# A change to a kernel

A Trainium2 kernel in raw Bass. Each change is traced through the code before it is run; then its result is given, and at the end why.

## The inputs

From the reference program:

~~~python
D_MODEL = 1024
BATCH = 1
SEQ = 256
DEPTH = 1
PLE_DIM = 256
HEAD_DIM = 64
D_MIX = D_MODEL
SB_HEADS = D_MIX // 2 // HEAD_DIM
RET_HEADS = D_MIX // 2 // HEAD_DIM
SB_WIDTH = SB_HEADS * HEAD_DIM
RET_WIDTH = RET_HEADS * HEAD_DIM
D_IN = 3 * SB_WIDTH + 4 * RET_WIDTH
Q_BLOCK = 128
RET_CHUNK = 128
ROPE_BASE = 10000.0
N_EXPERTS = 32
TOP_K = 4
D_EXPERT = D_MODEL
SWIGLU_LIMIT = 7.0
SWIGLU_ALPHA = 1.702
MOE_BLOCK = 128
EPS = 1e-6
DEPTH_2 = 2
CHUNK = 64
N_MIXERS = 2
N_LAYERS_A = (DEPTH_2 + 1) // 2
N_LAYERS_B = DEPTH_2 // 2
SGU_BLOCK = 128
SGU_WIDTH = 2 * D_MODEL
SGU_GROUPS = 16
SGU_GROUP_DIM = SGU_WIDTH // SGU_GROUPS
RWKV_HEAD_DIM = 64
RWKV_HEADS = D_MODEL // RWKV_HEAD_DIM
DECAY_LORA = 64
AAA_LORA = 64
MV_LORA = 32
GATE_LORA = 128
FFN_HIDDEN = 4 * D_MODEL
RMS_EPS = 1e-6
LN_EPS = 1e-5
GN_EPS = 64e-5
_drawn_inputs = setup_inputs
def setup_inputs(seed=0):
    out = dict(first_inputs(seed))
    for name, value in second_inputs(seed + 1).items():
        if name != "x":
            out[name + "_2"] = value
    return out
def setup_inputs(seed=0):
    import zlib
    import numpy as np
    out = dict(_drawn_inputs(seed))
    spreads = {}
    factors = {'sb_q_gain': 3.634,
     'sb_k_gain': 2.885,
     'b_up_gate': 5.627,
     'b_down': 6.476,
     'g_ple_norm': 8.0,
     'sgu_b_in_2': 6.988,
     'sgu_ln_g_2': 5.258,
     'sgu_ln_b_2': 8.0,
     'rwkv_w_lora_a_2': 8.0,
     'rwkv_w_lora_b_2': 8.0,
     'rwkv_a0_2': 7.311,
     'rwkv_k_k_2': 29.043,
     'rwkv_k_a_2': 5.419,
     'rwkv_ln_g_2': 6.317,
     'rwkv_ln_b_2': 28.106}
    for name, (base, spread) in spreads.items():
        noise = np.random.default_rng([zlib.crc32(name.encode()), seed]).standard_normal(out[name].shape)
        drawn = base * np.exp(spread * noise) if base else spread * noise
        out[name] = __import__('jax').numpy.asarray(drawn.astype(out[name].dtype))
    for name, factor in factors.items():
        out[name] = (out[name] * factor).astype(out[name].dtype)
    return out
~~~

## The kernel

This version passes the check below. Parts that the changes do not touch are left out, as marked.

~~~python
from contextlib import ExitStack
import numpy as np
import concourse.bass as bass
from concourse import mybir
F32 = mybir.dt.float32
F32R = mybir.dt.float32r
BF16 = mybir.dt.bfloat16
I32 = mybir.dt.int32
U32 = mybir.dt.uint32
ALU = mybir.AluOpType
ACT = mybir.ActivationFunctionType
AX = mybir.AxisListType
P = 128
T = 256
TC = T // P
D = 1024
KC = D // P
BANK = 512
HD = 64
HEADS = 8
PAIRS = HEADS // 2
HW = HEADS * HD
PLE = 256
EXPERTS = 32
TOPK = 4
CAP = 64
MAX_EXTRA = T * TOPK // (CAP + 1) + 1
# ... lines 28 to 33 stand in the diff
LIST = 192
LIMIT = 7.0
ALPHA = 1.702
EPS = 1e-6
SGU = 2048
GROUPS = 16
FF = 4096
RH = 16
CH = 64
GN_EPS = 64e-5
LN_EPS = 1e-5
MIX_R, MIX_K, MIX_V, MIX_W, MIX_A, MIX_G = range(6)
COLS = {}
for _name, _n in (("g_mix", 8), ("sb_q", 1), ("sb_k", 1), ("g_ffn", 8), ("g_ffn_rows", 8), ("g_ple", 8), ("n_mix0", 8), ("n_mix1", 8), ("n_ffn0", 8),
                  ("n_ffn1", 8), ("b_u", 16), ("mu", 48), ("w0", 8), ("a0", 8), ("k_k", 8), ("k_a", 8),
                  ("r_k", 8)):
    COLS[_name] = sum(_n for _, _n in COLS.values()), _n
NCOLS = sum(_n for _, _n in COLS.values())
ROWS = {}
for _name, _n in (("ret_q", HD), ("ret_k", HD), ("gn_g", HW), ("gn_b", HW),
# ... lines 54 to 60 left out
        self.sem, self.n = sem, 0
# ... lines 62 to 65 left out
class Core:
    def __init__(self, nc, dram, out, ctx):
# ... lines 68 to 73 left out
        self.x = ctx.enter_context(nc.sbuf_tensor("x", [P, TC, D], F32))
        with ExitStack() as rounded:
            self.xT_r = rounded.enter_context(nc.sbuf_tensor("xT_r", [P, KC, T], F32R))
        self.xT = ctx.enter_context(nc.sbuf_tensor("xT", [P, KC, T], F32))
        self.ident = ctx.enter_context(nc.sbuf_tensor("ident", [P, P], F32))
        self.cols = ctx.enter_context(nc.sbuf_tensor("cols", [P, NCOLS], F32))
        self.diag = ctx.enter_context(nc.sbuf_tensor("diag", [P, TC, P], F32))
        self.stat = ctx.enter_context(nc.sbuf_tensor("stat", [P, 8], F32))
        self.banks = ctx.enter_context(nc.psum_tensor("banks", [P, 8, BANK], F32))
        self.dve_chain = Chain(ctx.enter_context(nc.semaphore("dve_chain")))
        self.act_chain = Chain(ctx.enter_context(nc.semaphore("act_chain")))
        self.root = ctx.enter_context(nc.sbuf_tensor("root", [P, 2, RH], F32))
# ... lines 86 to 93 left out
            chain(dve, v.tensor_tensor(t, t, var, ALU.mult))
            chain(dve, v.scalar_tensor_tensor(y if step < 2 else var, t, 1.5, y, ALU.add, ALU.mult))
    def open_experts(self):
        self.experts = es = ExitStack()
        def sb(name, shape, dt=F32):
            return es.enter_context(self.nc.sbuf_tensor(name, shape, dt))
        def sem(name):
            self.expert_semaphores.append(self.nc.alloc_semaphore(name))
            return self.expert_semaphores[-1]
        self.expert_semaphores = []
        self.front = sb("front", [P, FRONT * SLOT])
        self.w_router = sb("w_router_sb", [P, KC, EXPERTS])
        self.b_router = sb("b_router_sb", [P, EXPERTS])
        self.upto = sb("upto", [P, P])
        self.number = sb("number", [P, BLOCKS * 2 * CAP])
        self.expert_no = sb("expert_no", [P, EXPERTS])
        self.extra_col = sb("extra_col", [P, 3])
        self.work_list = sb("work_list", [1, LIST], I32)
        self.y = sb("e_y", [P, BANK])
        self.router_in, self.r_const_in, self.list_in, self.b_down_in = (sem(n) for n in (
# ... lines 114 to 121 stand in the diff
    def load_down(self, sp, e, h, slot=None, landed=None):
        sp.dma_start(slot or self.slot(DOWN_SLOT[h]), self.dram["w_down"][bass.ds(e * (2 * P) + h * P, P), :]).then_inc(
            landed or self.down_in[h], 16)
    def load_expert_tables(self, sp):
        d = self.dram
        sp.dma_start(self.w_router[:, :, :], d["w_router"].rearrange("(k p) n -> p k n", p=P)).then_inc(
            self.router_in, 16)
        sp.dma_start(self.b_router[:, :], rows_to_all(self.row("b_router"))).then_inc(self.router_in, 16)
        for tile, name in ((self.upto, "upto"), (self.number, "number"), (self.expert_no, "expert_no"),
                           (self.extra_col, "extra_col")):
            sp.dma_start(tile[:, :], d[name]).then_inc(self.r_const_in, 16)
        for h in range(2):
            sp.dma_start(self.y[CAP * h:CAP * h + EXPERTS, :], d["b_down"][:, h * BANK:(h + 1) * BANK]).then_inc(
                self.b_down_in, 16)
        sp.dma_start(self.work_list[:, :], d["work_list"]).then_inc(self.list_in, 16)
    def open_ring(self, es, slots):
        self.ring = es.enter_context(self.nc.sbuf_tensor(f"ring_{self.stage}", [P, slots * 4096], F32))
    def semaphore(self, name):
        self.stage_semaphores.append(self.nc.alloc_semaphore(f"{name}_{self.stage}"))
        return self.stage_semaphores[-1]
# ... lines 142 to 149 left out
        at = COLS[name][0] + c
        return self.cols[:, at:at + n]
    def row(self, name):
        at, n = ROWS[name]
# ... lines 154 to 156 left out
class Norm:
# ... lines 158 to 205 left out
    def dve_low(self, dve, low, high):
        c = self.core
        for k in range(KC):
            dve.wait_ge(self.by_act, k // 2 * 2 + 2)
            c.nc.vector.scalar_tensor_tensor(low[:, k, :], self._bank(k // 2)[:, (k % 2) * T:(k % 2 + 1) * T],
                                             c.col(self.gain, k), high[:, k, :], ALU.mult,
                                             ALU.subtract).then_inc(self.by_dve, 1)
# ... lines 213 to 217 left out
class Turn:
# ... lines 219 to 239 left out
    def dve_low(self, dve, low, high, k):
        c = self.core
        dve.wait_ge(self.high_done, k // 2 * 2 + 2)
        c.nc.vector.scalar_tensor_tensor(low[:, k, :], self._half_bank(k), c.col(self.gain, k), high[:, k, :], ALU.mult,
                                         ALU.subtract).then_inc(self.low_done, 1)
# ... lines 245 to 258 left out
        ins = nc.tensor.matmul(out, lhs[i], rhs[i], start=start and i == 0, stop=stop and i == n - 1)
    return ins
def mixer_stage(c):
    nc, d = c.nc, c.dram
    SEGS = 7
    SB_Q, SB_K, SB_V, R_Q, R_K, R_V, R_G = range(SEGS)
    ORDER = (SB_Q, SB_K, R_Q, R_K, SB_V, R_V, R_G)
    DIAG = 2 * P + P
    SCALE = HD ** -0.5
    c.next_embedding = EmbeddingWeights(c)
    with ExitStack() as under:
        w_part = [under.enter_context(nc.sbuf_tensor(f"m_w_{n}", [P, KC, BANK], F32R)) for n in ("hi", "lo")]
        x_part = [under.enter_context(nc.sbuf_tensor(f"m_x_{n}", [P, KC, T], F32R)) for n in ("hi", "lo")]
    c.open_experts()
    w_in = d["w_in"].rearrange("(k p) n -> p k n", p=P)
    w_out_rows = d["w_out"].rearrange("(k p) n -> p k n", p=P)
    with ExitStack() as es:
        def sb(name, shape, dt=F32):
            return es.enter_context(nc.sbuf_tensor(f"m_{name}", shape, dt))
        def sem(name):
# ... lines 279 to 287 stand in the diff
        val = sb("val", [P, 2, TC, HW])
        gate = sb("gate", [P, TC, HW])
        squares = sb("squares", [P, TC, HW])
        qkT = c.slot(3).rearrange("p (a i t) -> p a i t", a=4, i=PAIRS)
        decay = sb("decay", [P, HEADS, DIAG])
        angle = sb("angle", [P, 2, TC, HD // 2])
        reduced = sb("reduced", [P, 2, TC, HD // 2])
        table = sb("table", [P, 2, 4, TC, HD // 2])
        sufsum = sb("sufsum", [P, P])
        allneg = sb("allneg", [P, P])
        soft, positive = (c.slot(i)[:, 0:HEADS * DIAG].rearrange("p (h n) -> p h n", h=HEADS) for i in (4, 5))
        rope = [c.slot(4 + i // 2)[:, HEADS * DIAG + i % 2 * BANK:HEADS * DIAG + (i % 2 + 1) * BANK].rearrange(
            "p (c h d) -> p c h d", c=TC, h=HEADS) for i in range(4)]
        ssum = sb("ssum", [P, TC, HEADS])
        gains = sb("gains", [P, 2, HD])
        gain_col = sb("gain_col", [P, 2])
        gn_g = sb("gn_g", [P, HW])
        gn_b = sb("gn_b", [P, HW])
        pos_i = sb("pos_i", [P, TC], I32)
        pos = sb("pos", [P, TC])
        inv_freq = sb("inv_freq", [P, HD // 2])
        turns = sb("turns", [P, TC, HD // 2])
        warm = sb("warm", [P, 1])
        sincos = sb("sincos", [P, 2, TC, HD // 2])
        mean = sb("mean", [P, TC, HEADS])
        out_hi = sb("out_hi", [P, 4, D], F32R)
        scored = qk[:, 0:2, :, :].rearrange("p a c n -> p (a c n)")[:, 0:4 * DIAG].rearrange(
            "p (s i n) -> p s i n", s=2, i=2)
# ... lines 316 to 322 stand in the diff
        rstd, eps_sq = c.stat[:, 0:TC], c.stat[:, TC:2 * TC]
        x_in = [sem(f"x_in{h}") for h in range(2)]
        ident_in, cols_in, small_in, pos_in, freq_in, const_in = (sem(n) for n in (
            "ident_in", "cols_in", "small_in", "pos_in", "freq_in", "const_in"))
        w_piece = [sem(f"w_piece{i}") for i in range(4)]
        w_seg = [sem(f"w_seg{s}") for s in range(SEGS)]
        w_out_in = [sem(f"w_out_in{s}") for s in range(2)]
        turned, x_high, x_low = sem("turned"), sem("x_high"), sem("x_low")
        w_high, w_used = sem("w_high"), sem("w_used")
        w_low = [sem(f"w_low_{by}") for by in ("dve", "pool")]
        rstd_ready, angles_done, sines_done, tables_done = (sem(n) for n in (
            "rstd_ready", "angles_done", "sines_done", "tables_done"))
        allneg_done = sem("allneg_done")
        squared, squares_read, scaled, roped = (sem(n) for n in ("squared", "squares_read", "scaled", "roped"))
        sb_turned, r_turned = sem("sb_turned"), sem("r_turned")
        took_act, took_dve = sem("took_act"), sem("took_dve")
        z_done, z_read, small_exp, ln_done, soft_done, soft_masked = (sem(n) for n in (
            "z_done", "z_read", "small_exp", "ln_done", "soft_done", "soft_masked"))
        arg_done, exp_done, w_masked, y_done, y_taken = (sem(n) for n in (
            "arg_done", "exp_done", "w_masked", "y_done", "y_taken"))
# ... lines 343 to 345 left out
        y_high, y_low, out_high, yb_low = sem("y_high"), sem("y_low"), sem("out_high"), sem("yb_low")
        out_low_dve, out_low_pool = sem("out_low_dve"), sem("out_low_pool")
        r_squared, yb_done, yb_turned, yb_taken, mixed = (sem(n) for n in (
            "r_squared", "yb_done", "yb_turned", "yb_taken", "mixed"))
        X_B, TURN_B, Z_B, Y_B, R_B, BACK_B = 4, 0, 0, 2, 2, 4
        OUT_B = (6, 0)
# ... lines 352 to 357 left out
        with nc.Block() as block:
            @block.sync
            def _(sp):
# ... lines 361 to 366 left out
                def load(at):
                    s = ORDER[at]
                    sp.dma_start(raw[:, at % 2, :, :], w_in[:, :, s * HW:(s + 1) * HW]).then_inc(w_seg[at], 16)
                for i in range(4):
                    s = ORDER[0]
                    sp.dma_start(raw[:, 0, 2 * i:2 * i + 2, :], w_in[:, 2 * i:2 * i + 2, s * HW:(s + 1) * HW]).then_inc(
# ... lines 373 to 377 left out
                sp.dma_start(gn_b[:, :], rows_to_all(c.row("gn_b"))).then_inc(small_in, 16)
                sp.dma_start(sufsum[:, :], d["sufsum"]).then_inc(const_in, 16)
                sp.dma_start(decay[:, :, :], d["decay"].rearrange("p (h n) -> p h n", h=HEADS)).then_inc(const_in, 16)
                for at in range(2, SEGS):
                    for low in w_low:
                        sp.wait_ge(low, (at - 1) * KC // 2)
                    load(at)
                for i in range(2):
                    for low in w_low:
                        sp.wait_ge(low, (SEGS - 1 + i) * KC // 2)
                    sp.dma_start(w_out[i], w_out_rows[:, 4 * i:4 * i + 4, :]).then_inc(w_out_in[i], 16)
                c.load_expert_tables(sp)
                sp.wait_ge(soft_done, PAIRS)
                sp.wait_ge(roped, 2)
                c.load_up(sp, 0, 0)
                sp.wait_ge(arg_done, PAIRS)
                c.load_up(sp, 0, 1)
                sp.wait_ge(w_used, SEGS * KC)
                c.load_up(sp, 0, 2)
                c.load_up(sp, 0, 3)
# ... lines 398 to 403 stand in the diff
                def step(at, k):
                    pe.wait_ge(w_low[k % 2], (at * KC + k) // 2 + 1)
                    for tc in range(TC):
                        for n, (a, b) in enumerate(THREE):
                            ins = nc.tensor.matmul(
                                c.banks[:, proj(at, tc), :], x_part[a][:, k, tc * P:(tc + 1) * P],
                                w_part[b][:, k, :], start=k == 0 and n == 0, stop=k == KC - 1 and n == 2)
                    ins.then_inc(w_used, 1)
                def turn_heads(first, done):
                    for a in range(2):
                        for g in range(2):
                            for i in range(2):
                                p = 2 * g + i
                                for tc in range(TC):
                                    ins = nc.tensor.transpose(
                                        c.banks[:, TURN_B + 2 * a + g, i * T + tc * P:i * T + (tc + 1) * P],
                                        qk[:, first + a, tc, p * P:(p + 1) * P], c.ident[:, :])
                            ins.then_inc(done, 1)
                def scores(bank, keys, queries, p, stop):
                    for cols, rows in ((slice(0, T), slice(0, P)), (slice(T, DIAG), slice(P, T))):
# ... lines 424 to 513 left out
                pe.wait_ge(z_read, PAIRS)
# ... lines 515 to 519 left out
                        if k >= 3:
                            values(k // 2 - 1)
                    step(5, k)
                values(PAIRS - 1)
                pe.wait_ge(roped, 2)
                pe.wait_ge(exp_done, PAIRS)
                pe.wait_ge(y_taken, PAIRS)
                turn_heads(2, r_turned)
                for k in range(KC):
                    if k == 1:
                        pe.wait_ge(took_act, 4)
                        pe.wait_ge(took_dve, 4)
                    if k % 2:
                        retention_scores(k // 2)
                        if k >= 3:
                            retention_values(k // 2 - 1)
                    step(6, k)
                retention_values(PAIRS - 1)
                def project(tc, i, n, terms):
                    for term in terms:
# ... lines 540 to 546 stand in the diff
                def turn_back(tc):
                    pe.wait_ge(yb_done, tc + 1)
                    for p in range(PAIRS):
                        ins = nc.tensor.transpose(c.banks[:, BACK_B + tc, p * P:(p + 1) * P],
                                                  yb[:, tc, p * P:(p + 1) * P], c.ident[:, :])
                    ins.then_inc(yb_turned, 1)
                pe.wait_ge(v_taken, 4)
                pe.wait_ge(y_low, 1)
                pe.wait_ge(out_low_dve, 3)
                pe.wait_ge(out_low_pool, 1)
                project(0, 0, 0, range(3))
                project(0, 0, 1, range(3))
                project(1, 0, 0, range(3))
                project(1, 0, 1, range(2))
                pe.wait_ge(opened, TC)
                turn_back(0)
                project(1, 0, 1, [2])
                turn_back(1)
                pe.wait_ge(out_low_dve, 4)
                pe.wait_ge(out_low_pool, 4)
                for tc in range(TC):
                    pe.wait_ge(yb_taken, tc + 1)
                    project(tc, 1, 0, range(2))
                    pe.wait_ge(yb_low, tc + 1)
                    project(tc, 1, 0, [2]).then_inc(mixed, 1)
                    project(tc, 1, 1, range(3)).then_inc(mixed, 1)
            def out_low_part(eng, vec, i, k, nth, done):
                eng.wait_ge(out_high, nth)
                vec.tensor_tensor(out_part[i][1][:, k, :], w_out[i][:, k, :], out_part[i][0][:, k, :],
                                  ALU.subtract).then_inc(done, 1)
            def low_part(eng, vec, at, k):
                eng.wait_ge(w_high, at * KC + k + 1)
                vec.tensor_tensor(w_part[1][:, k, :], raw[:, at % 2, k, :], w_part[0][:, k, :],
                                  ALU.subtract).then_inc(w_low[k % 2], 1)
# ... lines 581 to 639 left out
            def _(act):
# ... lines 641 to 673 left out
                def take_y(p):
                    act.wait_ge(y_done, p + 1)
                    nc.scalar.activation(yT[:, p, :], c.banks[:, Y_B + p % 2, 0:T], ACT.Copy).then_inc(y_taken, 1)
# ... lines 677 to 719 left out
                log(2)
                log(3)
                high(5, 6, 7)
                high(6, 0)
                take_values(4, 0)
                nc.scalar.activation(warm[:, :], allneg[:, 0:1], ACT.Exp)
                exponent(0)
                high(6, 1, 2)
                exponent(1)
                take_y(0)
                high(6, 3, 4)
                exponent(2)
                take_y(1)
                high(6, 5, 6)
                exponent(3)
                take_y(2)
                high(6, 7)
                take_y(3)
                take_values(5, 1)
# ... lines 739 to 745 stand in the diff
                act.wait_ge(w_out_in[1], 16)
                act.wait_ge(roped, 2)
                act.wait_ge(arg_done, PAIRS)
                for k, decayed in ((3, 0), (0, 2), (1, 3), (2, 4)):
                    if decayed:
                        act.wait_ge(s_decayed, decayed)
                    nc.scalar.activation(out_part[1][0][:, k, :], w_out[1][:, k, :], ACT.Copy).then_inc(out_high, 1)
                act.wait_ge(w_used, SEGS * KC)
                for tc in range(TC):
                    nc.scalar.activation(gate[:, tc, :], c.banks[:, proj(6, tc), :], ACT.Silu,
                                         scale=rstd[:, tc:tc + 1]).then_inc(opened, 1)
                act.wait_ge(r_done, PAIRS)
                act.wait_ge(squares_read, 4)
# ... lines 759 to 765 stand in the diff
            def _(dve):
                chain, vec = c.dve_chain, nc.vector
                def low(at, *ks):
                    for k in ks:
                        low_part(dve, vec, at, k)
                def by_head(x):
                    return x.rearrange("p c (h d) -> p (c h) d", h=HEADS)
                def spread(x):
                    return x.rearrange("p c h -> p (c h)").unsqueeze(2).to_broadcast([P, TC * HEADS, HD])
                def normed(at):
                    dve.wait_ge(squared, at + 1)
                    if at:
                        dve.wait_ge(scaled, at)
                    vec.tensor_reduce(ssum[:, :, :].rearrange("p c h -> p (c h)"), by_head(squares[:, :, :]), AX.X,
                                      ALU.add).then_inc(squares_read, 1)
                    dve.wait_ge(squares_read, at + 1)
                    last = vec.scalar_tensor_tensor(ssum[:, :, :], ssum[:, :, :], 1.0 / HD,
                                                    eps_sq.unsqueeze(2).to_broadcast([P, TC, HEADS]), ALU.mult, ALU.add)
                    c.dve_rstd(dve, last, ssum[:, :, :].rearrange("p c h -> p (c h)"))
# ... lines 785 to 792 left out
                def soften(p):
# ... lines 794 to 796 left out
                    vec.scalar_tensor_tensor(soft[:, s, :], positive[:, s, :], 2.0, z, ALU.mult, ALU.subtract).then_inc(
# ... lines 798 to 802 left out
                def turn_positions(a):
# ... lines 804 to 812 left out
                    vec.tensor_tensor(v[:, :, :, 0, :], rope[0], rope[1], ALU.subtract)
# ... lines 814 to 848 left out
                for k in range(KC):
                    dve.wait_ge(x_high, k // 2 * 2 + 2)
                    vec.scalar_tensor_tensor(x_part[1][:, k, :], c.banks[:, X_B + k // 2, (k % 2) * T:(k % 2 + 1) * T],
                                             c.col("g_mix", k), x_part[0][:, k, :], ALU.mult,
                                             ALU.subtract).then_inc(x_low, 1)
# ... lines 854 to 889 left out
                softened(1)
                low(5, 4)
                softened(2)
                softened(3)
                low(5, 6)
                turn_positions(0)
                low(6, 0)
                turn_positions(1)
                low(6, 2, 4, 6)
                dve.wait_ge(v_taken, 4)
                chain(dve, vec.tensor_reduce(mean[:, :, :].rearrange("p c h -> p (c h)"), by_head(val[:, 1, :, :]), AX.X,
                                             ALU.add))
                vec.tensor_scalar(mean[:, :, :], mean[:, :, :], -1.0 / HD, None, ALU.mult).then_inc(mean_ready, 1)
                take_turned(2, 1, r_turned, (1.0, SCALE))
                take_turned(2, 3, r_turned, (1.0, SCALE))
                for p in range(PAIRS):
                    dve.wait_ge(s_done, p + 1)
                    if p >= 2:
                        dve.wait_ge(r_done, p - 1)
                    vec.tensor_tensor(scored[:, p % 2, :, :], pair_of_banks(Z_B), decay[:, 2 * p:2 * p + 2, :],
# ... lines 910 to 916 stand in the diff
                        out_low_part(dve, vec, 0, 3, 4, out_low_dve)
                    if p == 3:
                        out_low_part(dve, vec, 1, 2, 8, out_low_dve)
                dve.wait_ge(r_squared, 1)
                var = ssum[:, :, :].rearrange("p c h -> p (c h)")
                chain(dve, vec.tensor_reduce(var, by_head(squares[:, :, :]), AX.X, ALU.add))
                c.dve_rstd(dve, vec.tensor_scalar(var, var, 1.0 / HD, EPS, ALU.mult, ALU.add), var)
                for tc in range(TC):
                    chain(dve, vec.tensor_tensor(yb[:, tc, :].rearrange("p (h d) -> p h d", h=HEADS),
                                                 c.banks[:, R_B + tc, :].rearrange("p (h d) -> p h d", h=HEADS),
                                                 ssum[:, tc, :].unsqueeze(2).to_broadcast([P, HEADS, HD]), ALU.mult))
                    dve.wait_ge(gate_ready, tc + 1)
                    chain(dve, vec.tensor_tensor(yb[:, tc, :], yb[:, tc, :], gate[:, tc, :], ALU.mult))
                    vec.tensor_tensor(yb[:, tc, :], yb[:, tc, :], bias[:, tc, :], ALU.add).then_inc(yb_done, 1)
# ... lines 931 to 938 stand in the diff
                        v = c.x[:, tc, n * BANK:(n + 1) * BANK]
                        vec.tensor_tensor(v, v, c.banks[:, OUT_B[tc] + n, :], ALU.add)
def expert_stage(c):
    nc = c.nc
    E, E3 = EXPERTS, EXPERTS * (BLOCKS - 1)
    COUNT, EXPERT_AT, BLOCK_AT = 0, 64, 128
    with c.experts, ExitStack() as es:
        def sb(name, shape, dt=F32):
            return es.enter_context(nc.sbuf_tensor(name, shape, dt))
        def sem(name):
            return c.semaphore(name)
# ... lines 950 to 958 stand in the diff
        ones = sb("ones", [P, P])
        nothing = sb("nothing", [1, BANK], BF16)
        logits = sb("logits", [P, TC, E])
        top = sb("top", [P, TC, 8])
        top_i = sb("top_i", [P, TC, 8], U32)
        top_f = sb("top_f", [P, TC, 8])
        neg_max = sb("neg_max", [P, TC])
        gate = sb("gate", [P, TC, TOPK])
        gate_sum = sb("gate_sum", [P, TC])
        hit = sb("hit", [P, 2, TC, TOPK, E])
        gates = sb("gates", [P, TC, E])
        chosen = sb("chosen", [P, TC, BLOCKS - 1, E], BF16)
        ones16, upto16 = sb("ones16", [P, P], BF16), sb("upto16", [P, P], BF16)
        pairs, stacked = sb("pairs", [P, 2 * E]), sb("stacked", [P, E])
        warm = sb("warm", [P, 1])
        rank = sb("rank", [P, TC, E])
        spreadT = sb("spreadT", [2 * CAP, T])
        flag = sb("flag", [E3, 1])
        place = sb("place", [E3, 1])
# ... lines 978 to 1016 left out
        def lap_and_slot(load):
            if load == RING:
                return 0, SPARE
            return divmod(load - (load > RING), RING)
# ... lines 1021 to 1030 left out
        with nc.Block() as block:
            @block.sync
            def _(sp):
                def load(e, n, at):
                    if n < UPS:
                        c.load_up(sp, e, n, slots[at], landed[at])
                    else:
                        c.load_down(sp, e, n - UPS, slots[at], landed[at])
                def item(n, one):
                    for s in range(FRONT):
                        flat = FRONT * one + s
                        if not isinstance(n, int) or flat > RING:
                            back = RING if not isinstance(n, int) or flat > 2 * RING else RING + 1
                            ago, last = divmod(s - back, FRONT)
                            if last < UPS:
                                sp.wait_ge(up_used, n * (3 * UPS) + ((one + ago) * UPS + last + 1))
                            else:
                                sp.wait_ge(down_used, n * (3 * DOWNS) + ((one + ago) * DOWNS + last + 1 - UPS))
                        if flat == RING:
# ... lines 1050 to 1056 stand in the diff
                        if s < UPS:
                            sp.wait_ge(up_used, i * UPS + (s + 1 - UPS))
                        else:
                            sp.wait_ge(down_used, i * DOWNS + (s - UPS + 1 - DOWNS))
                        load(e, s, lap_and_slot(FRONT * (E - 1) + s)[1])
                sp.dma_start(chooser[:, :], c.dram["chooser"]).then_inc(chooser_in, 16)
                for i in range(3):
                    sp.dma_start(bias[i * E:(i + 1) * E, :], c.dram["b_up"]).then_inc(bias_in, 16)
                for one in range(1, 7):
                    item(0, one)
                with sp.Fori(1, (E - 5) // 3) as n:
                    for one in (4, 5, 6):
                        item(n, one)
                items = count(sp)
                with sp.Fori(E - 1, items) as i:
                    late_item(i, listed_at(sp, i + EXPERT_AT, E - 1))
                sp.wait_ge(down_used, DOWNS * (E - 1))
                c.next_embedding.load(sp)
            @block.gpsimd
            def _(pool):
# ... lines 1077 to 1099 left out
                for tc in range(TC):
                    pool.wait_ge(first_part, tc + 1)
                    nc.gpsimd.tensor_tensor(rest[:, tc, :], rest[:, tc, :], parts[:, 0, tc, :],
                                            ALU.subtract).then_inc(rest_done, 1)
                for tc in range(TC):
                    pool.wait_ge(second_part, tc + 1)
                    nc.gpsimd.tensor_tensor(parts[:, 2, tc, :], rest[:, tc, :], parts[:, 1, tc, :],
                                            ALU.subtract).then_inc(third_part, 1)
            @block.tensor
            def _(pe):
# ... lines 1110 to 1169 left out
                def weights(i, n):
                    one = i[1] if isinstance(i, tuple) else i if isinstance(i, int) else E - 1
                    lap, at = lap_and_slot(FRONT * one + n)
                    if isinstance(i, tuple):
                        pe.wait_ge(landed[at], i[0] * 32 + 16 * (lap + 1))
                    elif isinstance(i, int):
                        pe.wait_ge(landed[at], 16 * (lap + 1))
                    else:
                        pe.wait_ge(landed[at], i * 16 + 16 * (lap + 1 - (E - 1)))
                    return slots[at]
# ... lines 1180 to 1346 left out
            def _(dve):
                chain, v = c.dve_chain, nc.vector
                def rest_of_bias(i):
                    dve.wait_ge(bias_split, i + 1)
                    at = slice(0, (2 - i) * E)
                    v.tensor_tensor(bias[at, :], bias[at, :], bias_part[at, :], ALU.subtract).then_inc(bias_rest, 1)
# ... lines 1353 to 1484 left out
def embedding_stage(c):
# ... lines 1486 to 1490 left out
    with ExitStack() as es:
        def sb(name, shape, dt=F32):
            return es.enter_context(nc.sbuf_tensor(f"p_{name}", shape, dt))
        def sem(name):
            return c.semaphore(f"p_{name}")
# ... lines 1496 to 1508 left out
        def low(eng, vec, k):
            eng.wait_ge(w_high, k + 1)
            vec.tensor_tensor(w_part[1][:, k, :], w_raw[:, k, :], w_part[0][:, k, :], ALU.subtract).then_inc(
# ... lines 1512 to 1577 left out
def gating_stage(c):
    nc, d = c.nc, c.dram
    NB = SGU // BANK
    FK = SGU // P
# ... lines 1582 to 1585 left out
    with ExitStack() as es:
        def sem(name):
            return c.semaphore(name)
        def sb(name, shape, dt=F32):
            return es.enter_context(nc.sbuf_tensor(name, shape, dt))
# ... lines 1591 to 1598 left out
        y_part = [es.enter_context(nc.sbuf_tensor(f"g_y_{n}", [P, FK, T], F32R)) for n in ("hi", "lo")]
# ... lines 1600 to 1632 left out
        u_ready, s_done, y_ready, y_high, y_low = (sem(n) for n in (
            "u_ready", "gs_done", "g_y_ready", "g_y_high", "g_y_low"))
        with nc.Block() as block:
            @block.sync
            def _(sp):
# ... lines 1638 to 1660 left out
                sp.wait_ge(y_low, GROUPS // 2)
                c.next_ffn.load2(sp, 1, 1)
            @block.tensor
            def _(pe):
# ... lines 1665 to 1711 left out
                for f in range(FK):
# ... lines 1713 to 1717 left out
                    pe.wait_ge(y_low, f // 2 + 1)
                    for tc in range(TC):
                        for h in range(2):
                            for n, (a, b) in enumerate(THREE):
                                ins = nc.tensor.matmul(
                                    c.banks[:, 2 * tc + h, :], y_part[a][:, f, tc * P:(tc + 1) * P],
# ... lines 1724 to 1730 left out
            def _(act):
# ... lines 1732 to 1782 left out
                def high_y(b):
                    act.wait_ge(y_ready, b + 1)
                    nc.scalar.activation(y_part[0][:, 2 * b:2 * b + 2, :], uT[:, 2 * b:2 * b + 2, :],
                                         ACT.Copy).then_inc(y_high, 1)
# ... lines 1787 to 1797 left out
            def _(pool):
                c.clear_spent()
                def low(j, k):
                    pool.wait_ge(w_high, KC * j + k + 1)
                    nc.gpsimd.tensor_tensor(w_part[1][:, k, :], raw[j % 2][:, k * BANK:(k + 1) * BANK],
                                            w_part[0][:, k, :], ALU.subtract).then_inc(w_low[1], 1)
# ... lines 1804 to 1812 left out
                for f in range(1, FK, 2):
                    pool.wait_ge(w_high, OUT0 + f + 1)
                    nc.gpsimd.tensor_tensor(out_place(1, f), out_raw(f), out_place(0, f), ALU.subtract).then_inc(
                        w_low[1], 1)
            @block.vector
            def _(dve):
                chain, v = c.dve_chain, nc.vector
                def low(j, first=0, last=KC):
                    for k in range(first, last, 2):
                        dve.wait_ge(w_high, KC * j + k + 1)
                        v.tensor_tensor(w_part[1][:, k, :], raw[j % 2][:, k * BANK:(k + 1) * BANK],
                                        w_part[0][:, k, :], ALU.subtract).then_inc(w_low[0], 1)
# ... lines 1825 to 1878 left out
                def low_out(f):
                    dve.wait_ge(w_high, OUT0 + f + 1)
                    v.tensor_tensor(out_place(1, f), out_raw(f), out_place(0, f), ALU.subtract).then_inc(
# ... lines 1882 to 1890 left out
                def low_y(b):
                    dve.wait_ge(y_high, b + 1)
                    at = slice(2 * b, 2 * b + 2)
                    v.tensor_tensor(y_part[1][:, at, :], uT[:, at, :], y_part[0][:, at, :], ALU.subtract).then_inc(
                        y_low, 1)
# ... lines 1896 to 1919 left out
class EmbeddingWeights:
    def __init__(self, core):
        nc, d = core.nc, core.dram
        self.semaphores = []
        def sem(name):
            self.semaphores.append(nc.alloc_semaphore(f"p_{name}"))
            return self.semaphores[-1]
        with ExitStack() as es:
            es.enter_context(nc.sbuf_tensor("p_below_weights", [P, SLOT], F32))
            self.w_raw = es.enter_context(nc.sbuf_tensor("p_w_raw", [P, KC, D], F32))
            self.w_proj = es.enter_context(nc.sbuf_tensor("p_w_proj", [P, PLE // P, D], F32))
            self.pT = es.enter_context(nc.sbuf_tensor("p_pT", [P, PLE // P, T], F32))
# ... lines 1932 to 1944 left out
class GatingWeights:
    def __init__(self, core):
        nc = core.nc
        self.semaphores = []
        def sem(name):
            self.semaphores.append(nc.alloc_semaphore(f"g_{name}"))
            return self.semaphores[-1]
        with ExitStack() as es:
            es.enter_context(nc.sbuf_tensor("g_below_ring", [P, 4 * 4096], F32))
            ring = es.enter_context(nc.sbuf_tensor("g_ring", [P, 2 * 4096], F32))
# ... lines 1955 to 1958 left out
        to = self.raw[0].rearrange("p (k n) -> p k n", k=KC)
# ... lines 1960 to 1964 left out
class FeedForwardWeights:
    def __init__(self, core, layer, offset):
        nc, d = core.nc, core.dram
        self.semaphores = []
        def sem(name):
            self.semaphores.append(nc.alloc_semaphore(f"f{layer}_{name}"))
            return self.semaphores[-1]
        with ExitStack() as es:
            if offset:
                es.enter_context(nc.sbuf_tensor(f"f{layer}_below_ring", [P, offset], F32))
            ring = es.enter_context(nc.sbuf_tensor(f"f{layer}_ring", [P, 4 * 4096], F32))
# ... lines 1976 to 1991 left out
def ffn_stage(c, layer):
# ... lines 1993 to 1997 left out
    with ExitStack() as es:
        def sb(name, shape, dt=F32):
            return es.enter_context(nc.sbuf_tensor(f"f{layer}_{name}", shape, dt))
        def sem(name):
            return c.semaphore(f"f{layer}_{name}")
# ... lines 2003 to 2035 left out
        with nc.Block() as block:
# ... lines 2037 to 2127 left out
            def _(dve):
                vec = nc.vector
                def low1(s, count, j):
                    dve.wait_ge(w1_high, count)
                    vec.tensor_tensor(w1_lo[:, j, :, :], w1_raw[s][:, :, j * P:(j + 1) * P], w1_hi[:, j, :, :],
                                      ALU.subtract).then_inc(w1_low, 1)
                def low2(s, count, j):
                    dve.wait_ge(w2_high, count)
                    vec.tensor_tensor(w2_lo[:, j, :], w2_raw[s][:, j, :], w2_hi[:, j, :],
                                      ALU.subtract).then_inc(w2_low, 1)
# ... lines 2138 to 2146 left out
                def body(i, s, last):
# ... lines 2148 to 2152 left out
                    def work(j):
# ... lines 2154 to 2157 left out
                        vec.tensor_tensor(h_lo[:, j, :], square[:, j, :], h_hi[:, j, :], ALU.subtract).then_inc(
# ... lines 2159 to 2177 left out
def rwkv_stage(c):
# ... lines 2179 to 2188 left out
    with ExitStack() as es:
        def sb(name, shape, dt=F32):
            return es.enter_context(nc.sbuf_tensor(f"w_{name}", shape, dt))
        def sem(name):
            return c.semaphore(f"w_{name}")
        rounded = {}
        with ExitStack() as under:
            for i, n, used in ((0, 4, True), (4, 6, False), (10, 2, True), (12, 1, False), (13, 1, True), (14, 1, False),
                               (15, 1, True), (16, 3, False), (19, 1, True)):
                tile = under.enter_context(nc.sbuf_tensor(f"w_rounded_{i}", [P, n * UNIT], F32R))
                if used:
                    rounded[i] = tile
        with ExitStack() as under:
            w_v_raw = under.enter_context(nc.sbuf_tensor("w_v_raw", [P, 4 * UNIT], F32))
# ... lines 2203 to 2211 left out
        def flat(x):
# ... lines 2213 to 2232 left out
        xv_hi, xv_lo = c.xT_r, rounded[13][:, :].rearrange("p (k t) -> p k t", k=KC)
# ... lines 2234 to 2261 left out
        addend, centred, y_squared, yT = tok(1), tok(5), tok(8), feat(7)
# ... lines 2263 to 2312 left out
        SA_B, Y_B, ST_B = 0, (4, 5, 2, 3), 6
# ... lines 2314 to 2320 left out
        with nc.Block() as block:
            @block.sync
            def _(sp):
# ... lines 2324 to 2327 left out
                def load_half(dst, i, half, landed):
                    at = slice(half * BANK, (half + 1) * BANK)
                    sp.dma_start(dst[:, :, at], d["w_rkv"][i * D:(i + 1) * D, at].rearrange(
                        "(k p) n -> p k n", p=P)).then_inc(landed[half], 16)
# ... lines 2332 to 2374 left out
            def _(pool):
# ... lines 2376 to 2378 left out
                nc.gpsimd.memset(flat(keep).rearrange("p (n t) -> p n t", t=CH)[:, :, 0:1], 0.0).then_inc(keep_ready, 1)
# ... lines 2380 to 2417 left out
            def _(pe):
# ... lines 2419 to 2520 left out
                for n in range(0, GRAMS, 2):
# ... lines 2522 to 2525 left out
                    elif n < 8:
# ... lines 2527 to 2679 left out
                def project(tc):
# ... lines 2681 to 2687 left out
                    for i in range(2):
                        matmuls(nc, c.banks[:, Y_B[2 * tc + i], :],
                                [yT[:, q, tc * P:(tc + 1) * P] for q in range(KC)],
# ... lines 2691 to 2720 left out
            def _(act):
# ... lines 2722 to 2818 left out
                for i in range(4):
# ... lines 2820 to 2824 left out
                    nc.scalar.activation(yT[:, q:q + 4, tc * P:(tc + 1) * P],
# ... lines 2826 to 2828 left out
            def _(dve):
# ... lines 2830 to 2842 left out
                for q in range(KC + 1):
                    if q < KC:
                        vec.tensor_tensor(xx[:, q, 1:T], c.xT[:, q, 0:T - 1], c.xT[:, q, 1:T],
                                          ALU.subtract).then_inc(shifted, 1)
# ... lines 2847 to 2860 left out
                vec.tensor_tensor_scan(flat(run), flat(keep), flat(sig), 0.0, ALU.mult, ALU.add).then_inc(run_ready, 1)
# ... lines 2862 to 2903 left out
                def low_v(half, q):
                    dve.wait_ge(wv_high, 4 * half + q // 2 + 1)
                    at = w_v[:, q:q + 2, half * BANK:(half + 1) * BANK]
                    vec.tensor_tensor(w_v_lo[:, q:q + 2, half * BANK:(half + 1) * BANK], at,
                                      w_v_hi[half][q // 4][:, q % 4:q % 4 + 2, :], ALU.subtract).then_inc(wv_low, 1)
# ... lines 2909 to 2911 left out
                vec.tensor_tensor(xv_lo, xs[MIX_V], xv_hi[:, :, :], ALU.subtract).then_inc(xv_low_done, 1)
# ... lines 2913 to 2970 left out
                def centre(tc):
                    mu, y3 = moments[:, 2 * tc, :], centred[:, tc, :].rearrange("p (h n) -> p h n", h=RH)
                    for i in range(2):
                        hs = slice(i, RH, 2)
                        last = vec.tensor_tensor(y3[:, hs, :], by_head(c.banks[:, Y_B[2 * tc + i], :]),
                                                 mu[:, hs].unsqueeze(2).to_broadcast([P, 8, HD]), ALU.subtract)
# ... lines 2977 to 3008 left out
def finish_stage(c):
    nc, d = c.nc, c.dram
    with ExitStack() as es:
        gain = es.enter_context(nc.sbuf_tensor("final_gain", [P, D], F32))
        y = es.enter_context(nc.sbuf_tensor("y_out", [P, TC, D], F32))
        gain_in = c.semaphore("gain_in")
        y_ready = c.semaphore("y_ready")
# ... lines 3016 to 3119 left out
~~~

## The check

Each version is built for the chip and then run in the instruction-level simulator with its race detector on. The run must end, and the outputs must be finite and agree with the reference within bounds. A version can fail by a data race, a semaphore race, a deadlock, NaN or inf, wrong values, a read of memory that it has not written, or a refusal by the build. The simulator fills memory that was never written with NaN and refuses most reads of bytes that still belong to an earlier tile. The race detector takes semaphore waits and drains, with what follows from them, as order. Queue order serves between TensorE's matmuls and transposes, except in the row-tile case below; on another engine it does not order a compute instruction's write after an earlier compute instruction's read, whatever the distance. It also counts as data races, when nothing orders them, two engines on one PSUM bank and 32-partition quadrant, reads included; two matmuls from different row tiles of one tiling mode into one bank and quadrant; and two Pool instructions in which different Q7 cores both read or both write the same 16 partitions, the cores being counted from each operand's start partition. A wait on an engine's compute instruction covers its earlier compute instructions. Most reads of SBUF or PSUM bytes last written under another tensor's name are refused, padding included.

## Change 1, to the kernel above

~~~diff
--- before.py
+++ after.py
@@ -28,6 +28,7 @@
 BLOCKS = T // CAP
 UPS, DOWNS, SLOT = 4, 2, 4096
 FRONT = UPS + DOWNS
+EARLY = 2
 UP_SLOT, DOWN_SLOT = (5, 4, 1, 2), (3, 0)
 RING = FRONT + 3
 SPARE = RING
@@ -114,8 +115,11 @@
             "router_in", "r_const_in", "list_in", "b_down_in"))
         self.up_in = [sem(f"up_in{q}") for q in range(UPS)]
         self.down_in = [sem(f"down_in{h}") for h in range(DOWNS)]
+        self.early_in = [sem(f"early_in{q}") for q in range(EARLY)]
     def slot(self, i):
         return self.front[:, i * SLOT:(i + 1) * SLOT]
+    def early_slot(self, i):
+        return self.early_slots[:, i * SLOT:(i + 1) * SLOT]
     def load_up(self, sp, e, q, slot=None, landed=None):
         sp.dma_start(slot or self.slot(UP_SLOT[q]), self.dram["w_up"][bass.ds(e * P, P), q * SLOT:(q + 1) * SLOT]).then_inc(
             landed or self.up_in[q], 16)
@@ -279,9 +283,7 @@
             return c.semaphore(f"m_{name}")
         with ExitStack() as under:
             raw_r = under.enter_context(nc.sbuf_tensor("m_raw_r", [P, 2, KC * BANK], F32R))
-            under.enter_context(nc.sbuf_tensor("m_below_val", [P, 4 * TC * HW], F32))
-            val_r = under.enter_context(nc.sbuf_tensor("m_val_r", [P, 2, PAIRS, T], F32R))
-            under.enter_context(nc.sbuf_tensor("m_below_decay", [P, 2 * TC * HW], F32))
+            c.early_slots = under.enter_context(nc.sbuf_tensor("m_early_slots", [P, 2 * SLOT], F32))
             decay_r = under.enter_context(nc.sbuf_tensor("m_decay_r", [P, 4, D], F32R))
         raw = sb("raw", [P, 2, KC, BANK])
         qk = sb("qk", [P, 4, TC, HW])
@@ -316,7 +318,7 @@
         weight = scored
         yb, bias = qk[:, 2, :, :], qk[:, 3, :, :]
         yT = c.xT[:, :, :]
-        y_part = [(c.xT_r[:, PAIRS:2 * PAIRS, :], c.xT_r[:, 0:PAIRS, :]), (val_r[:, 0, :, :], val_r[:, 1, :, :])]
+        y_part = c.xT_r[:, PAIRS:2 * PAIRS, :], c.xT_r[:, 0:PAIRS, :]
         out_part = [(hi[:, :, :], raw_r[:, s, :].rearrange("p (k n) -> p k n", k=4)) for hi, s in (
             (out_hi, 1), (decay_r, 0))]
         w_out = [raw[:, s, :, :].rearrange("p k n -> p (k n)").rearrange("p (k n) -> p k n", k=4) for s in (1, 0)]
@@ -398,6 +400,9 @@
                 c.load_down(sp, 0, 1)
                 sp.wait_ge(s_done, PAIRS)
                 c.load_down(sp, 0, 0)
+                sp.wait_ge(yb_turned, TC)
+                for q in range(EARLY):
+                    c.load_up(sp, 1, q, c.early_slot(q), c.early_in[q])
             @block.tensor
             def _(pe):
                 qT, kT, rqT, rkT = (qkT[:, i, :, :] for i in range(4))
@@ -540,7 +545,7 @@
                         a, b = THREE[term]
                         for k in range(4):
                             ins = nc.tensor.matmul(
-                                c.banks[:, OUT_B[tc] + n, :], y_part[i][a][:, k, tc * P:(tc + 1) * P],
+                                c.banks[:, OUT_B[tc] + n, :], y_part[a][:, k, tc * P:(tc + 1) * P],
                                 out_part[i][b][:, k, n * BANK:(n + 1) * BANK], start=i == 0 and term == 0 and k == 0,
                                 stop=i == 1 and term == 2 and k == 3)
                     return ins
@@ -739,7 +744,7 @@
                 take_turned(2, 0, r_turned, (1.0, SCALE))
                 take_turned(2, 2, r_turned, (1.0, SCALE))
                 act.wait_ge(y_taken, PAIRS)
-                nc.scalar.activation(y_part[0][0], yT[:, 0:PAIRS, :], ACT.Copy).then_inc(y_high, 1)
+                nc.scalar.activation(y_part[0], yT[:, 0:PAIRS, :], ACT.Copy).then_inc(y_high, 1)
                 act.wait_ge(w_out_in[0], 16)
                 for k in range(4):
                     nc.scalar.activation(out_part[0][0][:, k, :], w_out[0][:, k, :], ACT.Copy).then_inc(out_high, 1)
@@ -759,7 +764,7 @@
                 nc.scalar.activation(squares[:, :, :], c.banks[:, R_B:R_B + TC, :], ACT.Square).then_inc(r_squared, 1)
                 for tc in range(TC):
                     act.wait_ge(yb_turned, tc + 1)
-                    nc.scalar.activation(y_part[1][0][:, :, tc * P:(tc + 1) * P],
+                    nc.scalar.activation(y_part[0][:, :, tc * P:(tc + 1) * P],
                                          c.banks[:, BACK_B + tc, :].rearrange("p (a t) -> p a t", a=PAIRS),
                                          ACT.Copy).then_inc(yb_taken, 1)
             @block.vector
@@ -910,7 +915,7 @@
                                       ALU.mult).then_inc(s_decayed, 1)
                     if p == 0:
                         dve.wait_ge(y_high, 1)
-                        vec.tensor_tensor(y_part[0][1], yT[:, 0:PAIRS, :], y_part[0][0], ALU.subtract).then_inc(y_low, 1)
+                        vec.tensor_tensor(y_part[1], yT[:, 0:PAIRS, :], y_part[0], ALU.subtract).then_inc(y_low, 1)
                         out_low_part(dve, vec, 0, 0, 1, out_low_dve)
                     if p == 1:
                         out_low_part(dve, vec, 0, 2, 3, out_low_dve)
@@ -931,8 +936,8 @@
                 for tc in range(TC):
                     dve.wait_ge(yb_taken, tc + 1)
                     at = slice(tc * P, (tc + 1) * P)
-                    vec.tensor_tensor(y_part[1][1][:, :, at], c.banks[:, BACK_B + tc, :].rearrange("p (a t) -> p a t", a=PAIRS),
-                                      y_part[1][0][:, :, at], ALU.subtract).then_inc(yb_low, 1)
+                    vec.tensor_tensor(y_part[1][:, :, at], c.banks[:, BACK_B + tc, :].rearrange("p (a t) -> p a t", a=PAIRS),
+                                      y_part[0][:, :, at], ALU.subtract).then_inc(yb_low, 1)
                 for tc in range(TC):
                     for n in range(2):
                         dve.wait_ge(mixed, 2 * tc + n + 1)
@@ -950,9 +955,9 @@
         c.stage_semaphores += c.expert_semaphores
         y, number, work_list = c.y, c.number, c.work_list
         more = sb("more_slots", [P, (SPARE + 1 - FRONT) * SLOT])
-        slots = [c.slot(i) for i in UP_SLOT + DOWN_SLOT] + [more[:, i * SLOT:(i + 1) * SLOT]
-                                                              for i in range(SPARE + 1 - FRONT)]
-        landed = c.up_in + c.down_in + [sem(f"slot_in{i}") for i in range(FRONT, SPARE + 1)]
+        slots = [c.slot(i) for i in UP_SLOT + DOWN_SLOT] + [c.early_slot(q) for q in range(EARLY)]
+        slots += [more[:, i * SLOT:(i + 1) * SLOT] for i in (1, 0)]
+        landed = c.up_in + c.down_in + c.early_in + [sem(f"slot_in{i}") for i in range(FRONT + EARLY, SPARE + 1)]
         squares = slots[RING - 1][:, 0:TC * D].rearrange("p (c n) -> p c n", c=TC)
         rest = c.xT[:, :, :].rearrange("p k t -> p (k t)").rearrange("p (c n) -> p c n", c=TC)
         parts = sb("parts", [P, 3, TC, D], BF16)
@@ -1050,7 +1055,7 @@
                             load(one, s, SPARE)
                             sp.wait_ge(root_done, 1)
                             load(one, s - 1, RING - 1)
-                        elif flat != RING - 1:
+                        elif flat >= FRONT + EARLY and flat != RING - 1:
                             load(n * 3 + one, s, lap_and_slot(flat)[1])
                 def late_item(i, e):
                     for s in range(FRONT):
~~~

### Trace

1. The hunks in order.
- `EARLY = 2`: new constant.
- `early_in`: two new semaphores; `early_slot(i)` slices `early_slots`.
- `under` block: `m_below_val`, `m_val_r` and `m_below_decay` give way to `m_early_slots`, `[P, 2 * SLOT]` F32.
- `y_part` becomes one pair (hi, lo) in `c.xT_r`, used for both halves i = 0 and 1.
- Sync: after `yb_turned >= TC`, two loads of expert 1's `w_up` into the early slots.
- `project`: reads `y_part[a]`.
- ACT: the first high copy is renamed; the copy out of `BACK_B + tc` now writes `y_part[0]`.
- DVE: `y_low` is renamed; `yb_low` now writes `y_part[1]`.
- Expert stage: `slots[6:8]` are the early slots, `slots[8]` is `more` 1, `slots[9]` is `more` 0; `landed` follows; loads with `flat` 6 and 7 are skipped.

2. Layout. The old block between `m_raw_r` and `m_decay_r` held 4·2·512 = 4096, 2·4·256 = 2048 and 2·2·512 = 2048 floats, 8192 in all. The new one holds 2·4096 = 8192, so `decay_r` stays in place. After `raw` come `qk` (4096), `val` (2048), `gate` (1024) and `squares` (1024). Early slot 0 therefore lies on `qk`, and early slot 1 on `val`, `gate` and `squares`.

3. Does `yb_turned >= 2` cover the last accesses to those bytes in the mixer?
- `turn_back(1)` waits `yb_done >= 2` and reads `yb` (`qk[:, 2]`); its last transpose increments `yb_turned`.
- `yb_done` sits on the DVE add of `bias` (`qk[:, 3]`). That add follows the reads of `gate`, the reduce over `squares` and the reduce over `val[:, 1]`, and a wait on a compute instruction covers the engine's earlier compute instructions.
- `scored` and `weight` (`qk[:, 0:2]`) and `val` are read by matmuls issued before `turn_back`.
- ACT's writes of `squares` and `gate` are reached through `r_squared` and `opened`.
- Pool's work on `gate` and `bias` is in lines left out; `gate_ready` is waited before `yb_done`.
- After `yb_done`, the printed DVE lines touch only `y_part`, `c.x` and banks.

The two early DMAs are ordered after every printed access.

4. Does the new write of `y_part[0]` overtake the i = 0 reads? PE's order is `project(0,0,0)`, `project(0,0,1)`, `project(1,0,0)`, `project(1,0,1, range(2))`, `turn_back(0)`, `project(1,0,1,[2])`, `turn_back(1)`.
- tc = 0: ACT waits `yb_turned >= 1` and writes columns 0:128. Every i = 0 read of columns 0:128 precedes `turn_back(0)`. The one projection after it, `project(1,0,1,[2])`, reads columns 128:256, which are disjoint.
- tc = 1: ACT waits `yb_turned >= 2` and writes columns 128:256. `turn_back(1)` follows `project(1,0,1,[2])`, so that read is covered.
- DVE's read of `y_part[0]` for `y_low` is ordered by `pe.wait_ge(y_low, 1)`, then `yb_turned`.
- ACT's own first write is ordered by `y_high`, `y_low`, `yb_turned`.

Both trips close on `act.wait_ge(yb_turned, tc + 1)`.

5. `y_part[1]`, written by DVE after `yb_taken >= tc + 1`, inherits the same chain for its own column half, and its earlier DVE write is covered through `y_low`. PE reads the new halves after `yb_taken` and `yb_low`, as before. Both views have shape `[P, 4, T]` and dtype F32R, like `val_r[:, j]`.

6. Aliasing of `xT_r` and `xT`. `y_part[0]` lies on `xT[:, 4:8]` and `y_part[1]` on `xT[:, 0:4]`, which is `yT[:, 0:PAIRS]`. The last printed read of `yT` is the `y_low` subtraction, which overwrites it in place; the new writes come later. In the expert stage `rest = c.xT` must be written under its own name before it is read; those lines are left out, but all eight chunks were already last written as `xT_r` before the change, so the change alters no name there.

7. Slot map and counts, with RING = 9, SPARE = 9, FRONT = 6.
- `slots` has 6 + 2 + 2 = 10 entries; `landed` has 4 + 2 + 2 + len(range(8, 10)) = 10.
- `item(0, 1)`: flat 6 and 7 are now skipped, and `lap_and_slot` gives (0, 6) and (0, 7), which are expert 1, n = 0 and 1. These match `load_up(sp, 1, q, ...)`.
- flat 8 is skipped and loaded at flat 9, together with SPARE; flat 10 and 11 load as before.
- PE waits `landed[6] >= 16`, met by the early load alone.
- Lap 1 of slot 6 is flat 16 (`divmod(15, 9)` = (1, 6)). Its wait has `back` = 10, `divmod(4 - 10, 6)` = (-1, 4), so `down_used >= 3`. In step with `flat - back` = 6 this looks off, so s is recomputed: flat 16 is one = 2, s = 4, giving load one + ago = 1, last = 4, which is flat 10.

8. Correction of step 7: `divmod(4 - 10, 6)` is (-1, 4 - 10 + 6) = (-1, 0), so last = 0, and the wait is `up_used >= 1·4 + 0 + 1 = 5`, the use of flat 6. That load takes `landed[6]` to 32, which is 16·(lap + 1). The per-slot counts are unchanged, and `early_in` joins `expert_semaphores`, so it outlives the mixer like `up_in`.

9. What else lies on the early bytes in the expert stage? Offsets in floats from the end of `open_experts`:
- Mixer: `raw` 0 to 8192, early slots 8192 to 16384.
- Expert stage: `more` is the first `sb` and keeps 4·4096 = 16384 floats.
- `more` 0 and 1 span 0 to 8192 and serve as `slots[9]` and `slots[8]`.
- `more` 2 and 3 span 8192 to 16384, are no longer named, and coincide with the early slots.

No live tile overlaps them, and `parts` and later tiles keep their addresses. `squares = slots[8]` moves to `more` 1, and its load still follows `sp.wait_ge(root_done, 1)`. SPARE moves to `more` 0, over `raw`, which PE last read in the previous block. Both DMA writes and PE reads of the early slots go under `m_early_slots`, written whole before the `landed` wait.

10. Does opening `more_slots` over those bytes, with the DMAs still in flight at the block's end, cause a stale-tile read? The check refuses most reads of bytes last written under another name; the last writer is `m_early_slots` itself. `EmbeddingWeights` starts at an earlier base (`front`'s start, with `w_raw` one SLOT above it), and its load lines are left out; its 4096 + 8192 + 2048 + 512 floats fall inside `front` (24576), away from the early slots. Other uses of `slots[6]` or `slots[7]` as scratch could sit in lines left out; the printed lines show none.

11. Deadlock: the sync engine's new wait is on `yb_turned`, which needs nothing the sync engine issues later. It reaches 2 through two increments from PE in order.

12. Weighing. No printed line leaves an access unordered, and the sizes and semaphore counts agree. The riskiest new accesses are ACT's rewrite of `y_part[0]` columns 128:256, closed by `act.wait_ge(yb_turned, tc + 1)` with `turn_back(1)` after `project(1, 0, 1, [2])`, and the early DMAs over `qk`, `val`, `gate` and `squares`, closed by `sp.wait_ge(yb_turned, TC)`. The remaining risk is a race with unprinted Pool or expert-stage lines. The version is expected to pass.

Verdict before the run: it passes the check (chance of passing: 80 in 100).

### Result

The version passed the check. It also gave the right result on a Trainium2 chip.

## Why change 1 passed

A near version read memory that it had not written, or went out of bounds:

~~~text
RuntimeError: Attempt to read data for sbuf tensor more_slots (id: 58) accessed memory that's potentially conflicting with
  - m_early_slots (line 285, 
~~~

From that version to this one:

~~~diff
--- before.py
+++ after.py
@@ -30,5 +30,4 @@
 FRONT = UPS + DOWNS
 EARLY = 2
-MORE_SLOT = 2, 3, 1, 0
 UP_SLOT, DOWN_SLOT = (5, 4, 1, 2), (3, 0)
 RING = FRONT + 3
@@ -120,4 +119,6 @@
     def slot(self, i):
         return self.front[:, i * SLOT:(i + 1) * SLOT]
+    def early_slot(self, i):
+        return self.early_slots[:, i * SLOT:(i + 1) * SLOT]
     def load_up(self, sp, e, q, slot=None, landed=None):
         sp.dma_start(slot or self.slot(UP_SLOT[q]), self.dram["w_up"][bass.ds(e * P, P), q * SLOT:(q + 1) * SLOT]).then_inc(
@@ -283,5 +284,5 @@
         with ExitStack() as under:
             raw_r = under.enter_context(nc.sbuf_tensor("m_raw_r", [P, 2, KC * BANK], F32R))
-            early_slots = under.enter_context(nc.sbuf_tensor("m_early_slots", [P, 2 * SLOT], F32))
+            c.early_slots = under.enter_context(nc.sbuf_tensor("m_early_slots", [P, 2 * SLOT], F32))
             decay_r = under.enter_context(nc.sbuf_tensor("m_decay_r", [P, 4, D], F32R))
         raw = sb("raw", [P, 2, KC, BANK])
@@ -402,5 +403,5 @@
                 sp.wait_ge(yb_turned, TC)
                 for q in range(EARLY):
-                    c.load_up(sp, 1, q, early_slots[:, q * SLOT:(q + 1) * SLOT], c.early_in[q])
+                    c.load_up(sp, 1, q, c.early_slot(q), c.early_in[q])
             @block.tensor
             def _(pe):
@@ -955,5 +956,6 @@
         y, number, work_list = c.y, c.number, c.work_list
         more = sb("more_slots", [P, (SPARE + 1 - FRONT) * SLOT])
-        slots = [c.slot(i) for i in UP_SLOT + DOWN_SLOT] + [more[:, i * SLOT:(i + 1) * SLOT] for i in MORE_SLOT]
+        slots = [c.slot(i) for i in UP_SLOT + DOWN_SLOT] + [c.early_slot(q) for q in range(EARLY)]
+        slots += [more[:, i * SLOT:(i + 1) * SLOT] for i in (1, 0)]
         landed = c.up_in + c.down_in + c.early_in + [sem(f"slot_in{i}") for i in range(FRONT + EARLY, SPARE + 1)]
         squares = slots[RING - 1][:, 0:TC * D].rearrange("p (c n) -> p c n", c=TC)
~~~

The weakest place is the hand-over of the two early loads from the mixer to the expert stage. By allocation order, `m_early_slots` lies at floats 8192 to 16384, after `m_raw_r` (2·8·512 = 8192). These are the bytes of pieces 2 and 3 of `more_slots` (4·4096 = 16384).

The deciding rule is the check's: most reads of bytes last written under another tensor's name are refused. The near version wrote through `early_slots[:, q * SLOT:(q + 1) * SLOT]`, but took `slots[6]` and `slots[7]` from `more` with `MORE_SLOT = 2, 3, 1, 0`. The addresses matched and the names did not. The message names that pair, `more_slots` read against `m_early_slots`. The reader is likely PE's first use of expert 1's `w_up`; the message names no instruction.

This version keeps the handle as `c.early_slots` and puts `[c.early_slot(q) for q in range(EARLY)]` into `slots`, so writer and reader share one name and `more` 2 and 3 are unused. `sp.wait_ge(yb_turned, TC)` orders the loads after the printed uses of `qk`, `val`, `gate` and `squares`. With the same addresses, the near version would likely give right values on a chip (not run).

The trace in hindsight. Steps 9 and 10 decided it: both the write and the read go under `m_early_slots`. Steps 3 and 4 closed the races.

Step 7 is false: "`divmod(4 - 10, 6)` = (-1, 4)", "`down_used >= 3`" and "flat 10". The value is (-1, 0), so the wait is `up_used >= 5`, on flat 6, as step 8 corrected.

Step 3 rested on left-out Pool lines and left-out PE reads of `scored` and `val`, step 6 on the left-out write of `rest`, and step 10 on left-out `EmbeddingWeights` loads. The pass settles these doubts for the check.

To carry over. When one stage preloads data into SBUF bytes that a later stage allocates under its own tensor, check that the later read uses the handle that the DMA wrote through. Most reads of those bytes under another name are refused by the check, even where the addresses match.
